# A change to a kernel

A Trainium2 kernel in raw Bass for eight cores. Each change is traced through the code before it is run; then its result is given, and at the end why.

## The inputs

From the reference program:

~~~python
D_MODEL = 1024
BATCH = 1
SEQ = 2048
DEPTH = 1
N_MIXERS = 2
ATTN_HEADS = 16
ATTN_KV_HEADS = 2
ATTN_HEAD_DIM = 64
WINDOW = 128
BLOCK = 128
ATTN_QKV_WIDTH = (ATTN_HEADS + 2 * ATTN_KV_HEADS) * ATTN_HEAD_DIM
MLSTM_HEADS = 8
MLSTM_QK_DIM = 64
MLSTM_V_DIM = 128
CHUNK = 64
MLSTM_IN_WIDTH = MLSTM_HEADS * (2 * MLSTM_QK_DIM + 2 * MLSTM_V_DIM) + 2 * MLSTM_HEADS
D_FF = 2816
CONV_WIDTH = 3
PLE_DIM = 256
LN_EPS = 1e-5
ALPHA = (2.0 * DEPTH) ** 0.25
BETA = (8.0 * DEPTH) ** -0.25
kernel_name = "hybrid_swa_sink_mlstm_convffn_deepnorm"
N_ATTN_LAYERS = _n_layers_of(0)
N_MLSTM_LAYERS = _n_layers_of(1)
_drawn_inputs = setup_inputs
def setup_inputs(seed: int = 0) -> dict:
    key = jax.random.key(seed)
    ks = jax.random.split(key, 24)
    nrm = lambda k, shape: jax.random.normal(k, shape, jnp.float32)
    NA, NM = N_ATTN_LAYERS, N_MLSTM_LAYERS
    f_bias = jnp.broadcast_to(jnp.linspace(3.0, 6.0, MLSTM_HEADS, dtype=jnp.float32), (NM, MLSTM_HEADS))
    mlstm_b_gates = jnp.concatenate(
        [0.1 * nrm(ks[8], (NM, MLSTM_HEADS)), f_bias + 0.1 * nrm(ks[9], (NM, MLSTM_HEADS))], axis=-1)
    return {
        "x": nrm(ks[0], (BATCH, SEQ, D_MODEL)),
        "p": nrm(ks[1], (DEPTH, BATCH, SEQ, PLE_DIM)),
        "attn_w_qkv": nrm(ks[2], (NA, D_MODEL, ATTN_QKV_WIDTH)) * D_MODEL ** -0.5,
        "attn_b_qkv": 0.02 * nrm(ks[3], (NA, ATTN_QKV_WIDTH)),
        "attn_sinks": 0.5 * nrm(ks[4], (NA, ATTN_HEADS)),
        "attn_w_o": nrm(ks[5], (NA, ATTN_HEADS * ATTN_HEAD_DIM, D_MODEL)) * (ATTN_HEADS * ATTN_HEAD_DIM) ** -0.5 * BETA,
        "mlstm_w_in": nrm(ks[6], (NM, D_MODEL, MLSTM_IN_WIDTH)) * D_MODEL ** -0.5,
        "mlstm_b_gates": mlstm_b_gates,
        "mlstm_w_out": nrm(ks[7], (NM, MLSTM_HEADS * MLSTM_V_DIM, D_MODEL)) * (MLSTM_HEADS * MLSTM_V_DIM) ** -0.5 * BETA,
        "ln1_g": 1.0 + 0.02 * nrm(ks[10], (DEPTH, D_MODEL)),
        "ln1_b": 0.02 * nrm(ks[11], (DEPTH, D_MODEL)),
        "ffn_w_up": nrm(ks[12], (DEPTH, D_MODEL, 2 * D_FF)) * D_MODEL ** -0.5,
        "ffn_conv_w": nrm(ks[13], (DEPTH, CONV_WIDTH, 2 * D_FF)) * CONV_WIDTH ** -0.5,
        "ffn_conv_b": 0.02 * nrm(ks[14], (DEPTH, 2 * D_FF)),
        "ffn_w_down": nrm(ks[15], (DEPTH, D_FF, D_MODEL)) * D_FF ** -0.5 * BETA,
        "ple_w": nrm(ks[16], (DEPTH, PLE_DIM, D_MODEL)) * PLE_DIM ** -0.5,
        "ple_gate_w": nrm(ks[17], (DEPTH, D_MODEL, D_MODEL)) * D_MODEL ** -0.5,
        "ple_gate_b": 0.02 * nrm(ks[18], (DEPTH, D_MODEL)),
        "ln2_g": 1.0 + 0.02 * nrm(ks[19], (DEPTH, D_MODEL)),
        "ln2_b": 0.02 * nrm(ks[20], (DEPTH, D_MODEL)),
    }
def setup_inputs(seed=0):
    import zlib
    import numpy as np
    out = dict(_drawn_inputs(seed))
    spreads = {}
    factors = {'attn_b_qkv': 5.879,
     'attn_sinks': 5.822,
     'ln1_g': 2.987,
     'ln1_b': 2.894,
     'ffn_conv_b': 6.984,
     'ple_gate_b': 64.0,
     'ln2_g': 8.07,
     'ln2_b': 8.379}
    for name, (base, spread) in spreads.items():
        noise = np.random.default_rng([zlib.crc32(name.encode()), seed]).standard_normal(out[name].shape)
        drawn = base * np.exp(spread * noise) if base else spread * noise
        out[name] = __import__('jax').numpy.asarray(drawn.astype(out[name].dtype))
    for name, factor in factors.items():
        out[name] = (out[name] * factor).astype(out[name].dtype)
    return out
~~~

## The kernel

This version passes the check below. Parts that the changes do not touch are left out, as marked.

~~~python
from contextlib import ExitStack
import numpy as np
import concourse.bass as bass
from concourse import mybir
F32 = mybir.dt.float32
F32R = mybir.dt.float32r
ALU = mybir.AluOpType
ACT = mybir.ActivationFunctionType
P = 128
CORES = 8
SEQ, D = 2048, 1024
HEADS, KV, HD = 16, 2, 64
PAIRS = HEADS // KV
FF, PLE = 2816, 256
WINDOW, CONV = 128, 3
KT = D // P
NF = FF // P
HALF = 512
TOK = SEQ // CORES
TB = TOK // P
HALO = CONV - 1
NQ = HALO + TOK
NK = WINDOW + NQ
HK = HALO + P
HR = HALO * PAIRS
# ... lines 26 to 30 left out
ORDER = ([("k", 0), ("q", 0), ("v", 0)] + [("q", j) for j in range(1, PAIRS)] + [("p", 0)]
# ... lines 32 to 34 left out
UNIT = {name: u for u, name in enumerate(ORDER)}
EARLY = 3
RAW = 6
SPLIT = 6
# ... lines 39 to 45 left out
C_BK = C_BQ + PAIRS
C_BV = C_BK + 1
C_END = C_BV + 1
# ... lines 49 to 51 left out
T_END = T_REAL + 1
H_DIST = 0
# ... lines 54 to 56 left out
H_END = H_SINK + KV
Z_PARTS = [(0, 4), (4, 6), (6, 7), (7, 8)]
ZN_PARTS = [(0, 1), (1, 4), (4, 7), (7, 8)]
# ... lines 60 to 65 left out
def build(nc, xT, pT_in, w_qkv, w_o, w_ple, w_gate, w_up, w_down, columns, tables, halo_tables, sinks,
# ... lines 67 to 70 left out
    with ExitStack() as ctx:
# ... lines 72 to 81 left out
        def new(name, shape, dt=F32):
            return nc.alloc_sbuf_tensor_at(name, shape, dt, offset=room(size(shape)))
        def share(*tensors):
            place = room(max(sum(size(s) for _, s, _ in ts) for ts in tensors))
            made = []
            for ts in tensors:
                o = place
                for name, shape, dt in ts:
                    made.append(nc.alloc_sbuf_tensor_at(name, shape, dt, offset=o))
                    o += size(shape)
            return made
        raw = [new(f"raw{i}", [P, 1024]) for i in range(RAW)]
        split = [[new(f"w{i}{part}", [P, 1024], F32R) for part in ("h", "l")] for i in range(SPLIT)]
        x_raw = new("x_raw", [P, KT, NK])
        xh, xl, x1h, x1l = share([("xh", [P, KT, NK], F32R), ("xl", [P, KT, NK], F32R)],
                                 [("x1h", [P, KT, NQ], F32R), ("x1l", [P, KT, NQ], F32R)])
        qh, ql, g2_b, b2_b, gelu0, gelu1, acth0, acth1, acth2, acth3, actl0, actl1, actl2, actl3, tap0, tap1 = share(
            [("qh", [P, PAIRS, NQ], F32R), ("ql", [P, PAIRS, NQ], F32R)],
            [("g2_b", [P, D], F32), ("b2_b", [P, D], F32)] + [(f"gelu{i}", [P, TOK], F32) for i in range(2)]
            + [(f"act{part}{i}", [P, TOK], F32R) for part in "hl" for i in range(ACTS)]
# ... lines 102 to 108 stand in the diff
        gelu, tap = (gelu0, gelu1), (tap0, tap1)
        ks = [new(f"k{part}", [P, NK], F32R) for part in ("h", "l")]
# ... lines 111 to 117 stand in the diff
        g1_b, b1_b, gate_bb = new("g1_b", [P, D]), new("b1_b", [P, D]), new("gate_bb", [P, D])
        cols, table = new("cols", [P, C_END]), new("table", [P, T_END])
        hal = new("hal", [P, H_END])
# ... lines 121 to 127 stand in the diff
        hsink, hm, hbias, hsmx, hesink, hden, hrden = (
            new(n, [P, KV]) for n in ("hsink", "hm", "hbias", "hsmx", "hesink", "hden", "hrden"))
        hmean, hvar = new("hmean", [P, HALO]), new("hvar", [P, HALO])
        hz, hsq = new("hz", [P, KT, HALO]), new("hsq", [P, KT, HALO])
        mhalf = new("mhalf", [P, HALO])
        stats, mv = new("stats", [P, TB, KT, 6]), new("mv", [P, TB, 2])
        rstd, shift = new("rstd", [P, TB, 1]), new("shift", [P, TB, 1])
        bank = [ctx.enter_context(nc.psum_tensor(f"bank{i}", [P, HALF], F32)) for i in range(8)]
        def sem(name):
            return ctx.enter_context(nc.semaphore(name))
        raw_in = [sem(f"raw_in{i}") for i in range(RAW)]
        early_in = [[sem(f"early_in{u}{i}") for i in range(2)] for u in range(EARLY)]
        early_hi, early_lo = sem("early_hi"), [sem("early_lo0"), sem("early_lo1")]
        x_in = [sem(f"x_in{i}") for i in range(KT)]
        cols_in, table_in, sinks_in, hal_in, p_in = (sem("cols_in"), sem("table_in"), sem("sinks_in"), sem("hal_in"),
                                                 sem("p_in"))
        rows1_in, rows2_in = sem("rows1_in"), sem("rows2_in")
        w_hi, w_lo_gp, w_lo_ve, w_used = sem("w_hi"), sem("w_lo_gp"), sem("w_lo_ve"), sem("w_used")
        const_ok, ident_ok, ones_ok = sem("const_ok"), sem("ident_ok"), sem("ones_ok")
        x_hi, x_lo, p_hi, p_lo = sem("x_hi"), sem("x_lo"), sem("p_hi"), sem("p_lo")
# ... lines 148 to 156 stand in the diff
        ple_ps, ple_ok = sem("ple_ps"), sem("ple_ok")
        z_ok, z_turned, z_read, ln1_ok, zn_ve, zn_act = sem("z_ok"), sem("z_turned"), sem("z_read"), sem("ln1_ok"), sem("zn_ve"), \
            sem("zn_act")
        x1_turned, x1_sum, x1_hi, x1_lo = sem("x1_turned"), sem("x1_sum"), sem("x1_hi"), sem("x1_lo")
        ln1_var, ln1_rstd, ln2_var, ln2_rstd, hz_var, hz_rstd = (sem("ln1_var"), sem("ln1_rstd"), sem("ln2_var"),
                                                                 sem("ln2_rstd"), sem("hz_var"), sem("hz_rstd"))
        hz_ps, hz_mean, hz_sq, hz_sum, hz_hi, hz_lo = (sem("hz_ps"), sem("hz_mean"), sem("hz_sq"), sem("hz_sum"), sem("hz_hi"),
                                                        sem("hz_lo"))
        gate_ps, gate_sum, gate_sig, resid, rows1_ok = (sem("gate_ps"), sem("gate_sum"), sem("gate_sig"), sem("resid"),
                                                        sem("rows1_ok"))
# ... lines 167 to 174 stand in the diff
            end = end or n + 1
            if n == KT - 1:
                return bank[B_O[0]][:, b * P:(b + 1) * P]
            return bank[rows_bank(b, n // 4)][:, n % 4 * P:(n % 4 + end - n) * P]
        def q_bank(j):
            return bank[B_Q[(j + 1) % 2]]
# ... lines 181 to 184 left out
        def low_done(u):
            return (w_lo_ve, lows_before(u + 1, True)) if low_on_vector(u) else (w_lo_gp, lows_before(u + 1, False))
        def blocks(w):
            return w[:, :].rearrange("p (k m) -> p k m", k=KT)
        def f32(ap):
            return ap.bitcast(F32)
        block = ctx.enter_context(nc.Block())
        @block.sync
        def _(sp):
            def load(u):
# ... lines 195 to 198 left out
                elif u >= RAW:
                    sp.wait_ge(*low_done(u - RAW))
                sp.dma_start(raw[u % RAW][:, :], weights[kind](i)).then_inc(raw_in[u % RAW], 16)
            def load_early(u, i):
                kind, n = ORDER[u]
                sp.dma_start(raw[u][:, i * HALF:(i + 1) * HALF],
                             weights[kind](n)[:, i * HALF:(i + 1) * HALF]).then_inc(early_in[u][i], 16)
# ... lines 206 to 231 left out
            for b, half, done, count in ((0, 1, y_ve, 1), (0, 0, y_gp, 1), (1, 0, y_ve, 2), (1, 1, y_ve, 3)):
                sp.wait_ge(done, count)
                sp.dma_start(out[b, :, half * HALF:(half + 1) * HALF],
                             y[:, b, half * HALF:(half + 1) * HALF]).then_inc(stored, 16)
            sp.wait_ge(stored, 16 * 2 * TB)
        @block.tensor
        def _(pe):
            def mm3(o, a, b, start, stop):
                pe.matmul(o, a[0], b[0], start=start, stop=False, skip_group_check=True)
                pe.matmul(o, a[0], b[1], start=False, stop=False, skip_group_check=True)
                return pe.matmul(o, a[1], b[0], start=False, stop=stop, skip_group_check=True)
            def stationary(u, o, x, x_ready=None):
                if u >= EARLY:
                    pe.wait_ge(*low_done(u))
                w = split[u % SPLIT]
                for k in range(KT):
                    if u < EARLY and k % (KT // 2) == 0:
                        pe.wait_ge(early_lo[k * 2 // KT], u + 1)
                    if x_ready == x_lo:
                        pe.wait_ge(x_lo, k + 1)
                    if x_ready == o_lo and k == PAIRS - 1:
                        pe.wait_ge(o_lo, PAIRS)
                    last = mm3(o, [blocks(w[i])[:, k, :] for i in range(2)], [x[i](k) for i in range(2)],
                               k == 0, k == KT - 1)
# ... lines 256 to 267 stand in the diff
                if j >= 1:
                    pe.wait_ge(logits_ok, TB * j)
                for b in range(TB):
                    for n, (a, e) in enumerate(((0, 0), (0, 1), (1, 0))):
                        for h in range(KV):
                            last = pe.matmul(bank[B_QK[h]][:, b * 2 * P:(b + 1) * 2 * P],
                                             qs[a][h * HD:(h + 1) * HD, j, HALO + b * P:HALO + (b + 1) * P],
                                             ks[e][h * HD:(h + 1) * HD, HALO + b * P:HALO + (b + 2) * P],
                                             start=n == 0, stop=n == 2, skip_group_check=True)
                last.then_inc(qk_ps, 1)
            def turn_v():
# ... lines 279 to 286 stand in the diff
                    if j >= 1:
                        pe.wait_ge(probT_ok[b], j)
                    for kt in range(2):
                        for h in range(KV):
                            last = pe.transpose(bank[B_PT[b]][:, (2 * kt + h) * P:(2 * kt + h + 1) * P],
                                                prob[:, b, h, kt * P:(kt + 1) * P], ident[:, :])
# ... lines 293 to 320 stand in the diff
                last.then_inc(h_qk, 1)
# ... lines 322 to 355 stand in the diff
            def keep_warm(n):
                for _ in range(n):
                    pe.matmul(bank[B_O[1]][:, 0:P], ones[:, :], ones[:, :], start=True, stop=True, skip_group_check=True)
            def project_o(n):
# ... lines 360 to 365 stand in the diff
            def turn_z(n):
                pe.wait_ge(z_ok, n + 1)
                if n == Z_PARTS[1][1]:
                    pe.wait_ge(z_read, 2)
                for b in range(TB):
# ... lines 371 to 375 left out
            def turn_x1(k):
                if k == 1:
                    pe.wait_ge(ple_ok, 2 * TB - 1)
# ... lines 379 to 385 left out
            def halo_mean(src):
                pe.matmul(bank[B_HALO][:, 0:KT * HALO], ones[:, :], src, start=True, stop=True,
                          skip_group_check=True).then_inc(hz_ps, 1)
            def gates(k):
                u = UNIT["g", k]
                pe.wait_ge(*low_done(u))
# ... lines 392 to 412 left out
            def down(f):
                pe.wait_ge(*low_done(UNIT["d", f]))
# ... lines 415 to 420 left out
                last.then_inc(w_used, 1)
            def down_last():
                def wait_for(f):
                    pe.wait_ge(*low_done(UNIT["d", f]))
# ... lines 425 to 431 left out
                for half in range(2):
                    for f in range(NF - LATE, NF):
                        last = down_part(f, 1, half)
                    last.then_inc(down_ps, 1)
# ... lines 436 to 468 stand in the diff
                    turn_z(n - 1)
            embed(1, 0, 0)
            turn_z(KT - 1)
            embed(1, 0, 1)
# ... lines 473 to 477 left out
            for k in range(KT):
# ... lines 479 to 481 left out
                if k == 0:
                    pe.wait_ge(ple_ok, 2 * TB)
# ... lines 484 to 495 left out
        def _(sc):
            def copy(o, i):
                return sc.activation(o, i, ACT.Copy)
            def high(kind, i):
                u = UNIT[kind, i]
                sc.wait_ge(raw_in[u % RAW], 16 * (u // RAW + (u % RAW >= EARLY)))
                if u >= SPLIT:
                    sc.wait_ge(w_used, u - SPLIT + 1)
                copy(split[u % SPLIT][0][:, :], raw[u % RAW][:, :]).then_inc(w_hi, 1)
            def x_high(k):
                sc.wait_ge(x_in[k], 16)
                copy(xh[:, k, :], x_raw[:, k, :]).then_inc(x_hi, 1)
            def q_high(j):
                sc.wait_ge(q_sum, j + 1)
                copy(qh[:, j, :], q_bank(j)[:, 0:NQ]).then_inc(q_hi, 1)
            def exps(j):
                for b in range(TB):
                    sc.wait_ge(logits_ok, j * TB + b + 1)
                    for h in range(KV):
# ... lines 515 to 523 stand in the diff
                    sc.activation(hprob[0:HR, h, :], hprob[0:HR, h, :], ACT.Exp, scale=hal[0:HR, H_SLOPE + h:H_SLOPE + h + 1],
                                  bias=hbias[0:HR, h:h + 1], accum_out=hden[0:HR, h:h + 1])
                sc.activation(hesink[0:HR, :], hsmx[0:HR, :], ACT.Exp).then_inc(h_exp, 1)
            def prob_out(j):
# ... lines 528 to 543 stand in the diff
                copy(split[u][0][:, s], raw[u][:, s]).then_inc(early_hi, 1)
            sc.wait_ge(ones_ok, 1)
            sc.activation(hesink[0:HR, :], ones[0:HR, 0:KV], ACT.Exp)
            for k in range(KT):
# ... lines 548 to 551 left out
            high_early(1, 1)
            sc.wait_ge(k_sum, 1)
            copy(ks[0][:, :], bank[B_Q[0]][:, 0:NK]).then_inc(k_hi, 1)
            high_early(2, 0)
# ... lines 556 to 593 stand in the diff
            for k in range(3):
                high("g", k)
            for b in range(TB):
                ple_out(1, b)
            sc.wait_ge(ln1_ok, 1)
            def normalise_z(part):
                n, end = ZN_PARTS[part]
                if part == len(ZN_PARTS) - 1:
                    sc.wait_ge(zn_ve, part + 1)
                sc.activation(zn[:, 1, n * P:end * P], z_rows(1, n, end), ACT.Identity, scale=rstd[:, 1, :],
                              bias=shift[:, 1, :]).then_inc(zn_act, 1)
            normalise_z(0)
            normalise_z(1)
            for k in range(KT):
                sc.wait_ge(x1_sum, k + 1)
                copy(x1h[:, k, HALO:NQ], bank[B_X1[k % 2]][:, 0:TOK]).then_inc(x1_hi, 1)
# ... lines 610 to 613 left out
                if k == KT - 2:
                    sc.wait_ge(hz_sum, 1)
                    copy(x1h[:, :, 0:HALO], hz[:, :, :]).then_inc(hz_hi, 1)
# ... lines 617 to 625 left out
            def new_tap(kind, a, f, free, done):
# ... lines 627 to 630 left out
                sc.activation(tap[a][:, :], up_bank(kind, f)[:, HALO:NQ], ACT.Identity, scale=cols[:, c + 2:c + 3],
                              bias=cols[:, c + 3:c + 4]).then_inc(done, 1)
# ... lines 633 to 652 left out
            sc.activation(y[:, 0, 0:HALF], bank[rows_bank(0, 0)][:, :], ACT.Identity, scale=rstd[:, 0, :],
                          bias=shift[:, 0, :]).then_inc(y_act, 1)
        @block.vector
        def _(ve):
            def own():
                ve.drain()
            def low(kind, i):
# ... lines 660 to 662 left out
                ve.tensor_tensor(w[1][:, :], raw[u % RAW][:, :], f32(w[0][:, :]), ALU.subtract).then_inc(w_lo_ve, 1)
            def low_early(u, i):
                s = slice(i * HALF, (i + 1) * HALF)
                ve.wait_ge(early_hi, 2 * u + i + 1)
                ve.tensor_tensor(split[u][1][:, s], raw[u][:, s], f32(split[u][0][:, s]), ALU.subtract).then_inc(early_lo[i], 1)
            def add_q(j):
                ve.wait_ge(*used("q", j))
                ve.tensor_scalar(q_bank(j)[:, 0:NQ], q_bank(j)[:, 0:NQ], table[:, T_QS + j:T_QS + j + 1],
                                 bqs[:, j:j + 1], ALU.mult, ALU.add).then_inc(q_sum, 1)
            def low_q(j):
                ve.wait_ge(q_hi, j + 1)
                ve.tensor_tensor(ql[:, j, :], q_bank(j)[:, 0:NQ], f32(qh[:, j, :]), ALU.subtract).then_inc(q_lo, 1)
            def logits(j):
                ve.wait_ge(qk_ps, j + 1)
                if j >= 1:
                    ve.wait_ge(prob_turned, TB * j)
                for b in range(TB):
                    for h in range(KV):
                        last = ve.tensor_tensor_reduce(prob[:, b, h, :], bank[B_QK[h]][:, b * 2 * P:(b + 1) * 2 * P],
                                                       table[:, T_DIST + b * 2 * P:T_DIST + (b + 1) * 2 * P],
# ... lines 683 to 714 stand in the diff
                ve.tensor_tensor(xl[:, k, :], x_raw[:, k, :], f32(xh[:, k, :]), ALU.subtract).then_inc(x_lo, 1)
                if k == 0:
                    low_early(0, 0)
            low_early(1, 0)
            ve.wait_ge(cols_in, 16)
            ve.wait_ge(*used("k", 0))
            ve.tensor_scalar(bank[B_Q[0]][:, 0:NK], bank[B_Q[0]][:, 0:NK], cols[:, C_BK:C_BK + 1], None,
                             ALU.add).then_inc(k_sum, 1)
# ... lines 723 to 725 left out
            ve.tensor_tensor(ks[1][:, :], bank[B_Q[0]][:, 0:NK], f32(ks[0][:, :]), ALU.subtract).then_inc(k_lo, 1)
# ... lines 727 to 729 left out
            low_q(0)
            ve.wait_ge(sinks_in, 16)
            ve.wait_ge(hal_in, 16)
            ve.tensor_scalar(nsink_b[:, :, :], sink_b[:, :, :], -1.0, None, ALU.mult)
# ... lines 734 to 791 stand in the diff
                for b in range(TB):
                    for n in range(first, end):
                        last = ln_stats(b, n, z_rows(b, n))
                return last
# ... lines 796 to 799 left out
            for n in range(KT):
                if n in (KT - 2, KT - 1):
                    first, end = Z_PARTS[n - KT + 2]
                    ve.wait_ge(z_turned, end)
                    ln1_stats(first, end).then_inc(z_read, 1)
                ve.wait_ge(*used("o", n))
                ve.scalar_tensor_tensor(x_raw[:, n, NK - NQ:NK], x_raw[:, n, NK - NQ:NK], ALPHA, bank[B_O[n % 2]][:, 0:NQ],
                                        ALU.mult, ALU.add).then_inc(z_ok, 1)
                if n % 2 == 0 and n + 3 < KT:
                    low("o", n + 3)
                if n == 1:
                    ve.wait_ge(rows1_in, 16 * 3)
                    ve.tensor_scalar(g1_b[:, :], g1_b[:, :], ALPHA, None, ALU.mult)
                    ve.tensor_scalar(b1_b[:, :], b1_b[:, :], ALPHA, None, ALU.mult).then_inc(rows1_ok, 1)
                if n == 5:
                    low("g", 1)
            for n, end in Z_PARTS[2:]:
                ve.wait_ge(z_turned, end)
# ... lines 818 to 825 left out
            def normalise_z(part):
                n, end = ZN_PARTS[part]
# ... lines 828 to 940 left out
        def _(gp):
            gp.memset(ones[:, :], 1.0 / D).then_inc(ones_ok, 1)
            gp.memset(ident[:, :], 0.0).then_inc(const_ok, 1)
# ... lines 944 to 946 left out
            last.then_inc(hq_zero, 1)
# ... lines 948 to 950 left out
            def lows(first, end):
                for u in range(first, end):
                    if not low_on_vector(u):
                        w = split[u % SPLIT]
                        gp.wait_ge(w_hi, u + 1 - EARLY)
                        gp.tensor_tensor(w[1][:, :], raw[u % RAW][:, :], f32(w[0][:, :]), ALU.subtract).then_inc(w_lo_gp, 1)
            def inverse_deviation(o, var):
                gp.tensor_scalar(o, var, EPS, None, ALU.add)
                gp.drain()
                return gp.tensor_tensor(o, o, mhalf[:, 0:o.shape[-1]], ALU.pow)
            for u in range(EARLY):
                gp.wait_ge(early_hi, 2 * u + 2)
# ... lines 963 to 971 stand in the diff
                return ap.unsqueeze(2).to_broadcast([P, KT, HALO])
            def per_token(ap):
                return ap.unsqueeze(1).to_broadcast([P, KT, HALO])
            lows(UNIT["g", 3], UNIT["g", 5])
# ... lines 976 to 978 left out
            gp.tensor_tensor(hsq[:, :, :], hz[:, :, :], hz[:, :, :], ALU.mult).then_inc(hz_sq, 1)
# ... lines 980 to 989 left out
            gp.tensor_scalar(hz[:, :, :], hz[:, :, :], table[:, T_REAL:T_REAL + 1], None, ALU.mult).then_inc(hz_sum, 1)
            gp.wait_ge(rows1_ok, 1)
            lows(UNIT["ug", 0], UNIT["ug", 2])
            for b in range(TB):
# ... lines 994 to 997 left out
                gp.tensor_tensor(y[:, b, :], y[:, b, :], b1_b[:, :], ALU.add).then_inc(resid, 1)
# ... lines 999 to 1009 left out
def halo_and_tokens(a, core, before):
    first = core * TOK - before
# ... lines 1012 to 1051 left out
        bq.transpose(0, 2, 1).reshape(P, PAIRS), bkv.T], axis=1)
# ... lines 1053 to 1065 left out
    for core in range(CORES):
# ... lines 1067 to 1079 left out
~~~

## The check

Each version is built for the chip and then run in the instruction-level simulator with its race detector on. The run must end, and the outputs must be finite and agree with the reference within bounds. A version can fail by a data race, a semaphore race, a deadlock, NaN or inf, wrong values, a read of memory that it has not written, or a refusal by the build. The simulator fills memory that was never written with NaN and refuses most reads of bytes that still belong to an earlier tile.

## Change 1, to the kernel above

~~~diff
--- before.py
+++ after.py
@@ -102,7 +102,7 @@
             + [(f"tap{i}", [P, TOK], F32) for i in range(2)])
         oh, ol, zn, gate = share([("oh", [P, PAIRS, NQ], F32R), ("ol", [P, PAIRS, NQ], F32R)],
                                  [("zn", [P, TB, D], F32), ("gate", [P, TB, D], F32)])
-        prob, probT, y = share([("prob", [P, TB, KV, 2 * P], F32), ("probT", [P, TB, 2, KV, P], F32)],
+        prob, probT, y = share([("prob", [P, TB, KV, 2 * P], F32), ("probT", [P, 2 * TB, KV, P], F32)],
                                [("y", [P, TB, D], F32)])
         xs, x1s, qs, os_ = (xh, xl), (x1h, x1l), (qh, ql), (oh, ol)
         acts = ((acth0, actl0), (acth1, actl1), (acth2, actl2), (acth3, actl3))
@@ -111,7 +111,6 @@
         v_tmp = new("v_tmp", [P, NK])
         v = new("v", [P, TB + 1, P])
         v_first = new("v_first", [P, P])
-        o_tok = new("o_tok", [P, TB, KV * HD])
         ple = new("ple", [P, TB, D])
         p_raw = new("p_raw", [P, 2, TOK])
         ps_ = [new(f"p{part}", [P, 2, TOK], F32R) for part in ("h", "l")]
@@ -121,7 +120,9 @@
         ident, ones = new("ident", [P, P]), new("ones", [P, P])
         sink_b, nsink_b = new("sink_b", [P, KV, PAIRS]), new("nsink_b", [P, KV, PAIRS])
         bqs = new("bqs", [P, PAIRS])
-        negm, smx, esink, den, rden = (new(n, [P, 2, TB, KV]) for n in ("negm", "smx", "esink", "den", "rden"))
+        negm, esink, den = (new(n, [P, 2, TB, KV]) for n in ("negm", "esink", "den"))
+        rden = new("rden", [P, 2, TB, KV, HD])
+        rdenT = new("rdenT", [P, TOK])
         hprob, hprobT, hprobT_first = new("hprob", [P, KV, HK]), new("hprobT", [P, KV, HR]), new("hprobT_first", [P, KV, HR])
         hqs = [new(f"hq{part}", [P, P], F32R) for part in ("h", "l")]
         ho = new("ho", [P, KV * HD])
@@ -148,9 +149,10 @@
         k_sum, k_hi, k_lo = sem("k_sum"), sem("k_hi"), sem("k_lo")
         v_sum, v_turned, v_ok = sem("v_sum"), sem("v_turned"), sem("v_ok")
         q_sum, q_hi, q_lo = sem("q_sum"), sem("q_hi"), sem("q_lo")
-        qk_ps, logits_ok, sink_arg, exps_ok = sem("qk_ps"), sem("logits_ok"), sem("sink_arg"), sem("exps_ok")
+        qk_ps, logits_ok, exps_ok, rden_ok = sem("qk_ps"), sem("logits_ok"), sem("exps_ok"), sem("rden_ok")
         esink_ok, prob_turned, probT_ok = sem("esink_ok"), sem("prob_turned"), [sem("probT_ok0"), sem("probT_ok1")]
-        pv_ps, o_ok, o_turned, o_hi, o_lo = sem("pv_ps"), sem("o_ok"), sem("o_turned"), sem("o_hi"), sem("o_lo")
+        pv_ps, rden_turned, rdenT_ok, o_ok, o_hi, o_lo = (sem("pv_ps"), sem("rden_turned"), sem("rdenT_ok"), sem("o_ok"),
+                                                          sem("o_hi"), sem("o_lo"))
         hq_zero, hq_ok = sem("hq_zero"), sem("hq_ok")
         h_qk, h_max, h_exp, h_turned, h_probT = sem("h_qk"), sem("h_max"), sem("h_exp"), sem("h_turned"), sem("h_probT")
         h_pv, h_o, h_oT, h_hi, h_lo = sem("h_pv"), sem("h_o"), sem("h_oT"), sem("h_hi"), sem("h_lo")
@@ -167,8 +169,9 @@
         tapg_ok, tapu_ok, convg_ok, gelu_ok = sem("tapg_ok"), sem("tapu_ok"), sem("convg_ok"), sem("gelu_ok")
         prod_ok, act_hi, act_lo, down_ps = sem("prod_ok"), sem("act_hi"), sem("act_lo"), sem("down_ps")
         ln2_ok, y_act, y_ve, y_gp, stored = sem("ln2_ok"), sem("y_act"), sem("y_ve"), sem("y_gp"), sem("stored")
-        B_Q, B_QK, B_PT, B_PV, B_OT = (0, 1), (2, 3), (4, 5), 6, 7
-        B_O, B_X1, B_PLE, B_HALO = (0, 1), (1, 2), (2, 3), 3
+        B_Q, B_QK, B_PT, B_PV, B_V, B_VT = (0, 1), (2, 3), (4, 5), (6, 7), 6, 7
+        B_H, B_HS = 0, (0, 6)
+        B_O, B_X1, B_PLE, B_HALO = (0, 1), (1, 2), ((1, 1), (2, 3)), 3
         def rows_bank(b, half):
             return 4 + 2 * half + b
         def z_rows(b, n, end=None):
@@ -256,12 +259,22 @@
                 last.then_inc(w_used, 1)
             def tokens(x, first, n):
                 return [lambda k, i=i: x[i][:, k, first:first + n] for i in range(2)]
-            def project_q(j):
-                if j == 1:
-                    pe.wait_ge(k_lo, 1)
-                if j >= 2:
-                    pe.wait_ge(q_lo, j - 1)
-                stationary(UNIT["q", j], q_bank(j)[:, 0:NQ], tokens(xs, NK - NQ, NQ))
+            def project_q(j, first, end):
+                if first == 0:
+                    if j == 1:
+                        pe.wait_ge(k_lo, 1)
+                    if j >= 2:
+                        pe.wait_ge(q_lo, j - 1)
+                    if j >= 1:
+                        pe.wait_ge(*low_done(UNIT["q", j]))
+                if j == 0:
+                    return stationary(UNIT["q", 0], q_bank(0)[:, 0:NQ], tokens(xs, NK - NQ, NQ))
+                x, w = tokens(xs, NK - NQ, NQ), split[UNIT["q", j] % SPLIT]
+                for k in range(first, end):
+                    last = mm3(q_bank(j)[:, 0:NQ], [blocks(w[i])[:, k, :] for i in range(2)], [x[i](k) for i in range(2)],
+                               k == 0, k == KT - 1)
+                if end == KT:
+                    last.then_inc(w_used, 1)
             def scores(j):
                 pe.wait_ge(q_lo, j + 1)
                 pe.wait_ge(k_lo, 1)
@@ -279,8 +292,8 @@
                 pe.wait_ge(v_sum, 1)
                 pe.wait_ge(ident_ok, 1)
                 for i in range(TB + 1):
-                    pe.transpose(bank[B_OT][:, i * P:(i + 1) * P], v_tmp[:, HALO + i * P:HALO + (i + 1) * P], ident[:, :])
-                pe.transpose(bank[B_OT][0:HALO, HALF - P:HALF], v_tmp[:, 0:HALO], ident[:, :]).then_inc(v_turned, 1)
+                    pe.transpose(bank[B_VT][:, i * P:(i + 1) * P], v_tmp[:, HALO + i * P:HALO + (i + 1) * P], ident[:, :])
+                pe.transpose(bank[B_VT][0:HALO, HALF - P:HALF], v_tmp[:, 0:HALO], ident[:, :]).then_inc(v_turned, 1)
             def turn_prob(j):
                 for b in range(TB):
                     pe.wait_ge(exps_ok, j * TB + b + 1)
@@ -293,28 +306,29 @@
                     last.then_inc(prob_turned, 1)
             def weigh_v(j):
                 pe.wait_ge(v_ok, 1)
-                if j >= 1:
-                    pe.wait_ge(o_ok, j)
+                pe.wait_ge(rdenT_ok, j + 1)
                 for b in range(TB):
                     pe.wait_ge(probT_ok[b], j + 1)
+                for t, first, end in ((1, 0, TOK), (0, 0, P), (2, P, TOK)):
+                    slots = slice(1, 3) if t == 1 else slice(t * 3 // 2, t * 3 // 2 + 1)
                     for h in range(KV):
-                        for kt in range(2):
-                            last = pe.matmul(bank[B_PV][:, (b * KV + h) * HD:(b * KV + h + 1) * HD],
-                                             probT[:, b, kt, h, :], v[:, b + kt, h * HD:(h + 1) * HD],
-                                             start=kt == 0, stop=kt == 1, skip_group_check=True)
+                        last = pe.matmul(bank[B_PV[j % 2]][h * HD:(h + 1) * HD, first:end], v[:, t, h * HD:(h + 1) * HD],
+                                         probT[:, slots, h, :], start=t == 1, stop=t == 2, skip_group_check=True)
                 last.then_inc(pv_ps, 1)
-            def turn_o(j):
-                pe.wait_ge(o_ok, j + 1)
-                if j >= 1:
-                    pe.wait_ge(o_lo, j)
+            def turn_rden(j):
+                pe.wait_ge(rden_ok, j + 1)
+                if j >= 2:
+                    pe.wait_ge(o_lo, j - 1)
                 for b in range(TB):
-                    last = pe.transpose(bank[B_OT][:, b * P:(b + 1) * P], o_tok[:, b, :], ident[:, :])
-                last.then_inc(o_turned, 1)
+                    last = pe.transpose(bank[B_PV[j % 2]][:, TOK + b * P:TOK + (b + 1) * P],
+                                        rden[:, j % 2, b].rearrange("p h d -> p (h d)"), ident[:, :])
+                last.then_inc(rden_turned, 1)
             def halo_scores():
                 pe.wait_ge(hq_ok, 1)
+                pe.wait_ge(o_lo, PAIRS - 3)
                 for n, (a, e) in enumerate(((0, 0), (0, 1), (1, 0))):
                     for h in range(KV):
-                        last = pe.matmul(bank[B_Q[h]][:, 0:HK],
+                        last = pe.matmul(bank[B_HS[h]][:, 0:HK],
                                          hqs[a][h * HD:(h + 1) * HD, :],
                                          ks[e][h * HD:(h + 1) * HD, 0:HK],
                                          start=n == 0, stop=n == 2, skip_group_check=True)
@@ -322,34 +336,32 @@
             def halo_turn_prob():
                 pe.wait_ge(h_exp, 1)
                 for h in range(KV):
-                    pe.transpose(bank[B_Q[0]][:, h * HR:(h + 1) * HR], hprob[0:HR, h, HALO:HK], ident[0:HR, 0:HR])
+                    pe.transpose(bank[B_H][:, h * HR:(h + 1) * HR], hprob[0:HR, h, HALO:HK], ident[0:HR, 0:HR])
                 for h in range(KV):
-                    last = pe.transpose(bank[B_Q[0]][0:HALO, (KV + h) * HR:(KV + h + 1) * HR], hprob[0:HR, h, 0:HALO],
+                    last = pe.transpose(bank[B_H][0:HALO, (KV + h) * HR:(KV + h + 1) * HR], hprob[0:HR, h, 0:HALO],
                                         ident[0:HR, 0:HR])
                 last.then_inc(h_turned, 1)
             def halo_weigh_v():
                 pe.wait_ge(h_probT, 1)
                 for h in range(KV):
                     s = slice(h * HD, (h + 1) * HD)
-                    pe.matmul(bank[B_Q[1]][0:HR, s], hprobT[:, h, :], v[:, 0, s], start=True, stop=False,
+                    pe.matmul(bank[B_H][0:HR, TOK + h * HD:TOK + (h + 1) * HD], hprobT[:, h, :], v[:, 0, s], start=True, stop=False,
                               skip_group_check=True)
-                    last = pe.matmul(bank[B_Q[1]][0:HR, s], hprobT_first[0:HALO, h, :], v_first[0:HALO, s],
+                    last = pe.matmul(bank[B_H][0:HR, TOK + h * HD:TOK + (h + 1) * HD], hprobT_first[0:HALO, h, :], v_first[0:HALO, s],
                                      start=False, stop=True, skip_group_check=True)
                 last.then_inc(h_pv, 1)
             def halo_turn_o():
                 pe.wait_ge(h_o, 1)
-                pe.transpose(bank[B_Q[0]][:, 0:HR], ho[0:HR, :], ident[0:HR, 0:HR]).then_inc(h_oT, 1)
+                pe.transpose(bank[B_H][:, 0:HR], ho[0:HR, :], ident[0:HR, 0:HR]).then_inc(h_oT, 1)
             def embed(i, b, k):
                 u = UNIT["p", i]
                 if (b, k) == (0, 0):
                     pe.wait_ge(*low_done(u))
                     pe.wait_ge(p_lo, 1)
-                if k == 0 and i == 0:
-                    pe.wait_ge(logits_ok, TB * PAIRS)
-                elif k == 0:
-                    pe.wait_ge(ple_ok, b + 1)
+                if k == 0 and (i, b) != (0, 0):
+                    pe.wait_ge(ple_ok, 1 if i == 0 else 2)
                 w = split[u % SPLIT]
-                last = mm3(bank[B_PLE[b]][:, :], [ps_[e][:, k, b * P:(b + 1) * P] for e in range(2)],
+                last = mm3(bank[B_PLE[i][b]][:, :], [ps_[e][:, k, b * P:(b + 1) * P] for e in range(2)],
                            [w[e][:, k * HALF:(k + 1) * HALF] for e in range(2)], k == 0, k == 1)
                 if k == 1:
                     last.then_inc(w_used if b == TB - 1 else ple_ps, 1)
@@ -360,6 +372,8 @@
                 if n == 0:
                     pe.wait_ge(h_lo, 1)
                     pe.wait_ge(o_lo, PAIRS - 1)
+                if n == 1:
+                    pe.wait_ge(ple_ok, TB)
                 if n >= 2:
                     pe.wait_ge(z_ok, n - 1)
                 stationary(UNIT["o", n], bank[B_O[n % 2]][:, 0:NQ], tokens(os_, 0, NQ), o_lo)
@@ -436,33 +450,36 @@
             pe.wait_ge(ones_ok, 1)
             keep_warm(WARM_START)
             stationary(UNIT["k", 0], bank[B_Q[0]][:, 0:NK], tokens(xs, 0, NK), x_lo)
-            project_q(0)
-            stationary(UNIT["v", 0], bank[B_PV][:, 0:NK], tokens(xs, 0, NK))
+            project_q(0, 0, KT)
+            stationary(UNIT["v", 0], bank[B_V][:, 0:NK], tokens(xs, 0, NK))
+            project_q(1, 0, KT // 2)
             for j in range(PAIRS - 1):
                 scores(j)
                 if j == 0:
                     turn_v()
-                if j >= 2:
-                    turn_o(j - 2)
-                project_q(j + 1)
+                if j >= 1:
+                    turn_rden(j - 1)
+                project_q(j + 1, KT // 2, KT)
                 if j >= 1:
                     weigh_v(j - 1)
+                if j + 2 < PAIRS:
+                    project_q(j + 2, 0, KT // 2)
+                else:
+                    for k in range(2):
+                        embed(0, 0, k)
+                    halo_scores()
                 turn_prob(j)
             scores(PAIRS - 1)
-            halo_scores()
-            turn_o(PAIRS - 3)
+            turn_rden(PAIRS - 2)
+            embed(0, 1, 0)
+            halo_turn_prob()
             weigh_v(PAIRS - 2)
-            for k in range(2):
-                embed(0, 0, k)
+            halo_weigh_v()
             turn_prob(PAIRS - 1)
-            halo_turn_prob()
-            turn_o(PAIRS - 2)
-            halo_weigh_v()
+            halo_turn_o()
+            turn_rden(PAIRS - 1)
+            embed(0, 1, 1)
             weigh_v(PAIRS - 1)
-            halo_turn_o()
-            for k in range(2):
-                embed(0, 1, k)
-            turn_o(PAIRS - 1)
             for n in range(KT):
                 project_o(n)
                 if n >= 1:
@@ -515,9 +532,16 @@
                         last = sc.activation(prob[:, b, h, :], prob[:, b, h, :], ACT.Exp, scale=-1.0,
                                              bias=negm[:, j % 2, b, h:h + 1], accum_out=den[:, j % 2, b, h:h + 1])
                     last.then_inc(exps_ok, 1)
+            def rden_out(j):
+                sc.wait_ge(rden_turned, j + 1)
+                if j >= 1:
+                    sc.wait_ge(o_ok, j)
+                copy(rdenT[:, :], bank[B_PV[j % 2]][:, TOK:2 * TOK]).then_inc(rdenT_ok, 1)
             def exp_sink(j):
-                sc.wait_ge(sink_arg, j + 1)
-                sc.activation(esink[:, j % 2], smx[:, j % 2], ACT.Exp).then_inc(esink_ok, 1)
+                for h in range(KV):
+                    last = sc.activation(esink[:, j % 2, :, h:h + 1], negm[:, j % 2, :, h:h + 1], ACT.Exp,
+                                         bias=sink_b[:, h, j:j + 1])
+                last.then_inc(esink_ok, 1)
             def halo_exps():
                 sc.wait_ge(h_max, 1)
                 for h in range(KV):
@@ -528,16 +552,16 @@
                 sc.wait_ge(prob_turned, j * TB + 1)
                 if j >= 1:
                     sc.wait_ge(pv_ps, j)
-                copy(probT[:, 0].rearrange("p a h q -> p (a h q)"), bank[B_PT[0]][:, :]).then_inc(probT_ok[0], 1)
+                copy(probT[:, 0:2].rearrange("p a h q -> p (a h q)"), bank[B_PT[0]][:, :]).then_inc(probT_ok[0], 1)
             def o_high(j):
-                sc.wait_ge(o_turned, j + 1)
-                copy(oh[:, j, HALO:NQ], bank[B_OT][:, 0:TOK]).then_inc(o_hi, 1)
+                sc.wait_ge(o_ok, j + 1)
+                copy(oh[:, j, HALO:NQ], bank[B_PV[j % 2]][:, 0:TOK]).then_inc(o_hi, 1)
             def ple_out(i, b):
                 if b == 0:
                     sc.wait_ge(ple_ps, i + 1)
                 else:
                     sc.wait_ge(*used("p", i))
-                copy(ple[:, b, i * HALF:(i + 1) * HALF], bank[B_PLE[b]][:, :]).then_inc(ple_ok, 1)
+                copy(ple[:, b, i * HALF:(i + 1) * HALF], bank[B_PLE[i][b]][:, :]).then_inc(ple_ok, 1)
             def high_early(u, i):
                 sc.wait_ge(early_in[u][i], 16)
                 s = slice(i * HALF, (i + 1) * HALF)
@@ -556,38 +580,41 @@
             high_early(2, 1)
             q_high(0)
             high("q", 1)
+            high("q", 2)
+            sc.wait_ge(v_turned, 1)
+            copy(v[:, :, :].rearrange("p t d -> p (t d)"), bank[B_VT][:, 0:HALF - P])
+            copy(v_first[0:HALO, :], bank[B_VT][0:HALO, HALF - P:HALF]).then_inc(v_ok, 1)
             for j in range(PAIRS):
                 if j >= 1:
                     prob_out(j - 1)
-                if j + 2 < PAIRS:
-                    high("q", j + 2)
-                elif j + 2 == PAIRS:
+                if j >= 2:
+                    o_high(j - 2)
+                if j >= 1:
+                    rden_out(j - 1)
+                if j == PAIRS - 1:
+                    halo_exps()
+                exps(j)
+                if j + 1 < PAIRS:
+                    q_high(j + 1)
+                exp_sink(j)
+                if j + 3 < PAIRS:
+                    high("q", j + 3)
+                elif j + 3 == PAIRS:
                     high("p", 0)
                 else:
-                    high("o", 0)
-                    high("o", 1)
-                if j == 0:
-                    sc.wait_ge(v_turned, 1)
-                    copy(v[:, :, :].rearrange("p t d -> p (t d)"), bank[B_OT][:, 0:HALF - P])
-                    copy(v_first[0:HALO, :], bank[B_OT][0:HALO, HALF - P:HALF]).then_inc(v_ok, 1)
+                    high("o", j + 2 - PAIRS)
                 if j == 1:
                     sc.wait_ge(p_in, 16)
                     copy(ps_[0][:, :, :], p_raw[:, :, :]).then_inc(p_hi, 1)
-                exps(j)
-                if j >= 2:
-                    o_high(j - 2)
-                if j == PAIRS - 1:
-                    halo_exps()
-                exp_sink(j)
-                if j + 1 < PAIRS:
-                    q_high(j + 1)
+                if j == PAIRS - 2:
+                    ple_out(0, 0)
             prob_out(PAIRS - 1)
             o_high(PAIRS - 2)
+            rden_out(PAIRS - 1)
             sc.wait_ge(h_oT, 1)
-            copy(oh[:, :, 0:HALO], bank[B_Q[0]][:, 0:HR].rearrange("p (t j) -> p j t", t=HALO)).then_inc(h_hi, 1)
+            copy(oh[:, :, 0:HALO], bank[B_H][:, 0:HR].rearrange("p (t j) -> p j t", t=HALO)).then_inc(h_hi, 1)
             o_high(PAIRS - 1)
-            for b in range(TB):
-                ple_out(0, b)
+            ple_out(0, 1)
             for n in range(2, KT):
                 high("o", n)
             high("p", 1)
@@ -683,32 +710,24 @@
                                                        -SLOPES[h * PAIRS + j], nsink_b[:, h, j:j + 1],
                                                        ALU.add, ALU.min, negm[:, j % 2, b, h:h + 1])
                     last.then_inc(logits_ok, 1)
-                own()
-                ve.tensor_tensor(smx[:, j % 2], negm[:, j % 2],
-                                 sink_b[:, :, j].unsqueeze(1).to_broadcast([P, TB, KV]), ALU.add).then_inc(sink_arg, 1)
             def inverse(j):
                 ve.wait_ge(exps_ok, TB * (j + 1))
                 ve.wait_ge(esink_ok, j + 1)
                 ve.tensor_tensor(den[:, j % 2], den[:, j % 2], esink[:, j % 2], ALU.add)
                 own()
-                ve.reciprocal(rden[:, j % 2], den[:, j % 2])
-                own()
+                ve.reciprocal(rden[:, j % 2], den[:, j % 2].unsqueeze(3).to_broadcast([P, TB, KV, HD])).then_inc(rden_ok, 1)
             def prob_out(j):
                 ve.wait_ge(prob_turned, j * TB + 2)
                 if j >= 1:
                     ve.wait_ge(pv_ps, j)
-                ve.tensor_copy(probT[:, 1].rearrange("p a h q -> p (a h q)"), bank[B_PT[1]][:, :]).then_inc(probT_ok[1], 1)
-            def normalise(j):
+                ve.tensor_copy(probT[:, 2:4].rearrange("p a h q -> p (a h q)"), bank[B_PT[1]][:, :]).then_inc(probT_ok[1], 1)
+            def divide_o(j):
+                pv = bank[B_PV[j % 2]]
                 ve.wait_ge(pv_ps, j + 1)
-                if j >= 1:
-                    ve.wait_ge(o_turned, j)
-                ve.tensor_tensor(o_tok[:, :, :].rearrange("p b (h d) -> p (b h) d", h=KV),
-                                 bank[B_PV][:, 0:TB * KV * HD].rearrange("p (c d) -> p c d", d=HD),
-                                 rden[:, j % 2].rearrange("p b h -> p (b h)").unsqueeze(2).to_broadcast([P, TB * KV, HD]),
-                                 ALU.mult).then_inc(o_ok, 1)
+                ve.tensor_tensor(pv[:, 0:TOK], pv[:, 0:TOK], rdenT[:, :], ALU.mult).then_inc(o_ok, 1)
             def low_o(j):
                 ve.wait_ge(o_hi, j + 1)
-                ve.tensor_tensor(ol[:, j, HALO:NQ], bank[B_OT][:, 0:TOK], f32(oh[:, j, HALO:NQ]),
+                ve.tensor_tensor(ol[:, j, HALO:NQ], bank[B_PV[j % 2]][:, 0:TOK], f32(oh[:, j, HALO:NQ]),
                                  ALU.subtract).then_inc(o_lo, 1)
             for k in range(KT):
                 ve.wait_ge(x_hi, k + 1)
@@ -734,58 +753,58 @@
             ve.tensor_tensor(hsink[0:HR, :], hal[0:HR, H_SINK:H_SINK + KV], hal[0:HR, H_INV:H_INV + KV], ALU.mult)
             own()
             ve.wait_ge(*used("v", 0))
-            ve.tensor_scalar(v_tmp[:, :], bank[B_PV][:, 0:NK], cols[:, C_BV:C_BV + 1], None, ALU.add).then_inc(v_sum, 1)
+            ve.tensor_scalar(v_tmp[:, :], bank[B_V][:, 0:NK], cols[:, C_BV:C_BV + 1], None, ALU.add).then_inc(v_sum, 1)
             for j in range(PAIRS):
                 if j >= 1:
                     prob_out(j - 1)
                 logits(j)
                 if j + 1 < PAIRS:
                     add_q(j + 1)
+                if j >= 2:
+                    low_o(j - 2)
+                if j + 1 < PAIRS:
+                    low_q(j + 1)
+                if j == PAIRS - 2:
+                    ve.wait_ge(hq_zero, 1)
+                    own()
+                    for i in range(2):
+                        last = ve.tensor_copy(hqs[i][:, 0:HR].rearrange("d (t j) -> d j t", t=HALO), f32(qs[i][:, :, 0:HALO]))
+                    last.then_inc(hq_ok, 1)
                 if j == PAIRS - 1:
+                    ve.wait_ge(h_turned, 1)
+                    ve.tensor_copy(hprobT[:, :, :].rearrange("p h r -> p (h r)"), bank[B_H][:, 0:KV * HR])
+                    ve.tensor_copy(hprobT_first[0:HALO, :, :].rearrange("p h r -> p (h r)"),
+                                   bank[B_H][0:HALO, KV * HR:2 * KV * HR]).then_inc(h_probT, 1)
+                inverse(j)
+                if j >= 1:
+                    divide_o(j - 1)
+                if j == PAIRS - 2:
                     ve.wait_ge(h_qk, 1)
                     for h in range(KV):
-                        ve.tensor_tensor_reduce(hprob[0:HR, h, :], bank[B_Q[h]][0:HR, 0:HK], hal[0:HR, H_DIST:H_DIST + HK],
+                        ve.tensor_tensor_reduce(hprob[0:HR, h, :], bank[B_HS[h]][0:HR, 0:HK], hal[0:HR, H_DIST:H_DIST + HK],
                                                 1.0, hsink[0:HR, h:h + 1], ALU.add, ALU.max, hm[0:HR, h:h + 1])
                     own()
                     ve.scalar_tensor_tensor(hbias[0:HR, :], hm[0:HR, :], -1.0, hal[0:HR, H_SLOPE:H_SLOPE + KV],
                                             ALU.mult, ALU.mult)
                     own()
                     ve.tensor_tensor(hsmx[0:HR, :], hal[0:HR, H_SINK:H_SINK + KV], hbias[0:HR, :], ALU.add).then_inc(h_max, 1)
-                if j >= 2:
-                    low_o(j - 2)
-                if j >= 1:
-                    inverse(j - 1)
-                if j + 1 < PAIRS:
-                    low_q(j + 1)
-                if j + 1 == PAIRS - 1:
-                    ve.wait_ge(hq_zero, 1)
-                    own()
-                    for i in range(2):
-                        last = ve.tensor_copy(hqs[i][:, 0:HR].rearrange("d (t j) -> d j t", t=HALO), f32(qs[i][:, :, 0:HALO]))
-                    last.then_inc(hq_ok, 1)
-                if j >= 1:
-                    normalise(j - 1)
-            ve.wait_ge(h_turned, 1)
-            ve.tensor_copy(hprobT[:, :, :].rearrange("p h r -> p (h r)"), bank[B_Q[0]][:, 0:KV * HR])
-            ve.tensor_copy(hprobT_first[0:HALO, :, :].rearrange("p h r -> p (h r)"),
-                           bank[B_Q[0]][0:HALO, KV * HR:2 * KV * HR]).then_inc(h_probT, 1)
-            prob_out(PAIRS - 1)
-            low_o(PAIRS - 2)
             ve.wait_ge(h_exp, 1)
             ve.tensor_tensor(hden[0:HR, :], hden[0:HR, :], hesink[0:HR, :], ALU.add)
             own()
             ve.reciprocal(hrden[0:HR, :], hden[0:HR, :])
-            inverse(PAIRS - 1)
+            own()
             ve.wait_ge(h_pv, 1)
             ve.tensor_tensor(ho[0:HR, :].rearrange("r (h d) -> r h d", h=KV),
-                             bank[B_Q[1]][0:HR, 0:KV * HD].rearrange("r (h d) -> r h d", h=KV),
+                             bank[B_H][0:HR, TOK:TOK + KV * HD].rearrange("r (h d) -> r h d", h=KV),
                              hrden[0:HR, :].unsqueeze(2).to_broadcast([HR, KV, HD]), ALU.mult).then_inc(h_o, 1)
-            normalise(PAIRS - 1)
+            prob_out(PAIRS - 1)
+            low_o(PAIRS - 2)
             ve.wait_ge(h_hi, 1)
-            ve.tensor_tensor(ol[:, :, 0:HALO], bank[B_Q[0]][:, 0:HR].rearrange("p (t j) -> p j t", t=HALO),
+            ve.tensor_tensor(ol[:, :, 0:HALO], bank[B_H][:, 0:HR].rearrange("p (t j) -> p j t", t=HALO),
                              f32(oh[:, :, 0:HALO]), ALU.subtract).then_inc(h_lo, 1)
+            divide_o(PAIRS - 1)
+            low_o(PAIRS - 1)
             low("o", 1)
-            low_o(PAIRS - 1)
             def ln_stats(b, part, src):
                 return ve.bn_stats(stats[:, b, part, :], src)
             def ln1_stats(first, end):
@@ -963,9 +982,14 @@
                 gp.tensor_tensor(split[u][1][:, HALF:], raw[u][:, HALF:], f32(split[u][0][:, HALF:]),
                                  ALU.subtract).then_inc(early_lo[1], 1)
             lows(EARLY, UNIT["q", 3])
-            gp.wait_ge(p_hi, 1)
-            gp.tensor_tensor(ps_[1][:, :, :], p_raw[:, :, :], f32(ps_[0][:, :, :]), ALU.subtract).then_inc(p_lo, 1)
-            lows(UNIT["q", 3], UNIT["g", 3])
+            for j in range(PAIRS - 2):
+                gp.wait_ge(rden_ok, j + 1)
+                lows(UNIT["q", 3] + j, UNIT["q", 4] + j)
+                if j == 1:
+                    gp.wait_ge(p_hi, 1)
+                    gp.tensor_tensor(ps_[1][:, :, :], p_raw[:, :, :], f32(ps_[0][:, :, :]), ALU.subtract).then_inc(p_lo, 1)
+            gp.wait_ge(h_max, 1)
+            lows(UNIT["o", 0], UNIT["g", 3])
             gp.wait_ge(ln1_var, 1)
             inverse_deviation(rstd[:, :, 0], mv[:, :, 1]).then_inc(ln1_rstd, 1)
             def per_block(ap):
~~~

### Trace

**1. Hunks in order.**
- `probT` becomes [P, 2·TB, KV, P]. `o_tok` and `smx` go. `rden` grows to [P,2,TB,KV,HD], and `rdenT` [P,TOK] is new.
- Semaphores `rden_ok`, `rden_turned`, `rdenT_ok` are new. `sink_arg` and `o_turned` go.
- Banks: PV alternates 6/7; V is 6, VT 7; halo uses 0, halo scores 0 and 6; PLE half 0 uses bank 1.
- PE: `project_q` is split in halves; `weigh_v` gives transposed output; `turn_rden` replaces `turn_o`; halo and embed work moves.
- Scalar: `rden_out`, a new `exp_sink`, reordered loop.
- Vector: `inverse` broadcasts, `divide_o` works in place, halo work moves.
- GpSimd: lows are paced by `rden_ok` and `h_max`.

**2. Space and shapes.** `rden` is 2·2·2·64·4 = 2048 B and `rdenT` 1024 B. `o_tok` gives back 1024 B, and `smx` with the old `rden` 64 B. Growth is 1984 B; the total cannot be formed, and growth is small. `reciprocal` has three free dims, with a step-0 source of the same shape.

**3. Does `weigh_v` pair blocks correctly?** The slot is 2b+kt and the v block is b+kt. t=1 uses slots 1 and 2 (b0/kt1, b1/kt0), 256 columns into 0:256. t=0 uses slot 0 into 0:128. t=2 uses slot 3 (2·3//2) into 128:256. This matches. M=64 lands at partitions 0 or 64. Each head's `start=True` clears bits in its own two quadrants, and t=0 and t=2 then add. The t=0 columns end without `stop`; the Trainium skill says `last_mm` has no effect, and group checks are skipped.

**4. Does the start flag damage the transposed `rden` in columns 256:512 of the bank?** Only bits are cleared, not data. `pe.wait_ge(rdenT_ok, j + 1)` also puts the scalar copy before the first matmul. The layout is (h d) × token, the same as the PV output, so `divide_o` multiplies matching elements. It has one PSUM and one SBUF input.

**5. The sink term.** The old value was exp(negm + sink). The new one is `activation(esink[..h], negm[..h], Exp, bias=sink_b[:, h, j:j+1])`, the same value. `sink_b` arrives through `sinks_in`, which vector waits for before `logits(0)`; scalar has passed `logits_ok`. The `own()` that vanished protected vector's own read of `negm`, which is gone too. `logits(j+2)` rewrites `negm` after `inverse(j)` waited `esink_ok`.

**6. Buffer reuse.** `rden[j%2]` is rewritten by `inverse(j+2)`, after `divide_o(j)` waited `pv_ps` j+1, which follows `turn_rden(j)` and its copy. `rdenT` is rewritten by `rden_out(j)` after `o_ok` ≥ j. `den` gets a drain between add and reciprocal. `probT` halves wait `pv_ps` ≥ j.

**7. PV banks.** `turn_rden(0)` in bank 6 follows `v_sum`. `turn_rden(1)` in bank 7 follows `weigh_v(0)`, which waited `v_ok`. `turn_rden(2)` waits `o_lo` ≥ 1, and `turn_rden(7)` waits `o_lo` ≥ 6, so `low_o(5)` has read bank 7.

**8. Split projections.** `project_q(1)` enters bank 0 after `k_lo`. `project_q(3)`, first half, waits `q_lo` ≥ 2, so `low_q(1)` has read bank 0. Scores and transposes between the halves go to other banks, so the accumulation bits survive. `w_used` still rises in unit order: q7 ends in trip 6 and p0 ends at `embed(0,1,1)`.

**9. Deadlock, first trips.** GpSimd's low q3 waits `rden_ok` 1, and PE needs q3 only at the end of trip 1. `inverse(0)` needs `exps(0)`, `exp_sink(0)` and, before it, `low_q(1)`. `q_high(1)` runs after `exps(0)`, and `project_q(1)` ends in PE trip 0. It closes. Trip 1: `turn_rden(0)`, `rden_out(0)`, `weigh_v(0)`, `divide_o(0)` form a chain without a cycle. `p_hi` is reached by scalar in trip 1, after `high("q", 4)`. Trip 2: `o_high(0)` waits `o_ok` 1, supplied in vector trip 1.

**10. Deadlock, last trips.** Low p0 waits `rden_ok` 6 and `high("p",0)` is in scalar trip 5, so `embed(0,0)` in PE trip 6 can run. `halo_scores` waits `hq_ok` (vector trip 6) and `o_lo` 5 (`low_o(4)`, the same trip). Vector reaches `h_qk` after `divide_o(5)`, whose `weigh_v(5)` precedes `halo_scores`. `embed(0,1,0)` waits `ple_ok` 1, from scalar trip 6. `h_exp`, `h_turned`, `h_probT`, `h_pv`, `h_o`, `h_oT` follow one another; `rden_out(7)` needs `turn_rden(7)`, after `halo_turn_o`, whose `h_o` precedes vector's `prob_out(7)`. `h_hi` then releases vector before `divide_o(7)`. No cycle.

**11. Banks 0 and 1 at the end.** `q_bank(7)` is bank 0; `halo_scores` follows `hq_ok`, after `low_q(7)`. `embed(0,0)` in bank 1 follows `scores(6)`, which waited `q_lo` 7. `project_o(0)` waits `h_lo`, and `project_o(1)` waits `ple_ok` 2. The two halo heads sit on different row tiles and use different banks.

**12. Is bank 6 free when `turn_rden(6)` writes it?** `halo_scores` puts head 1 in `B_HS[1]` = 6, columns 0:130, and vector reads it after `h_qk`. Vector's `inverse(6)` raises `rden_ok` to 7 *before* that read. PE's waits between `halo_scores` and `turn_rden(6)` are `exps_ok` 14, `probT_ok` 6, `q_lo` 8, `logits_ok` 14, `rden_ok` 7 and `o_lo` 5. None follows the halo read. The bytes are disjoint (256:512 against 0:130), but bank and quadrant are the same. By the Trainium skill's PSUM page, two engines on one bank × quadrant collide only when they access it at the same time. This is an unguarded ordering.

**13. Can they overlap in time?** After `halo_scores`, PE still has eight fp32 transposes and twelve score matmuls of 256 columns before `turn_rden(6)`. By then `hq_ok` has passed, so vector has only the `inverse(6)` work, one 256-column multiply and two 130-column reads. The `exps(6)` that `inverse` needs are already done, since `q_high(7)` came after them. The read should end well before the write. `weigh_v(6)`, which does overwrite columns 0:130, stands behind `halo_turn_prob` and its `h_exp` wait.

**14. Weighing.** Values, shapes, counts and progress close. The riskiest new access is the `rden` transpose into bank 6 beside the halo read. No semaphore closes it, only disjoint columns and about twenty PE instructions of distance. A detector that orders whole banks would report a race there; one that goes by bytes and by actual simultaneous bank use would not. The forecast leans narrowly to a pass, with a bank conflict as the alternative.

Verdict before the run: it passes the check (chance of passing: 57 in 100).

### Result

The version failed with a data race.

~~~text
PsumBankConflict: PSUM bank conflict (core 0): PE WRITE(bank6) and the earlier DVE READ(bank6) both use PSUM bank 6, partitions 0-31, and nothing orders them: the earlier instruction is DVE instruction #125 and engine PE is only synchronized with DVE instructions through #121.
Prior Instruction I-3826 : DVE TENSOR_TENSOR_REDUCE_ADD_MAX out=[dt.float32@hprob_120_set+130:[[260, 16], [1, 130]], dt.float32@hm_127_set+1:[[2, 16], [1, 1]]] in=[dt.float32@bank6_set:[[512, 16], [1, 130]], dt.float32@hal_109_set:[[136, 16], [1, 130]], dt.float32@hsink_126_set+1:[[2, 16], [1, 1]], 1] isa_opcode=174 verify=True op_name=TENSOR_TENSOR_REDUCE_ADD_MAX rd1_en=True subdim=0 shape=CustomDveShape.TTSS imm2=0.0 row=2 perf_max=0 stateful=False 
Current Instruction I-955 :  PE Matmult wait:S[o_lo]>=5 out=[dt.float32@bank6_set+256:[[512, 128], [1, 128]]] in=[dt.float32@ident_110_set:[[128, 128], [1, 128]], dt.float32@rden_118_set:[[512, 128], [1, 128]]] start_tensor_calc=True stop_tensor_calc=True is_transpose=True tile_size=(128, 128) tile_position=(0, 0) 
~~~

## Trying a fix

Step 12 found it: I-955 is `turn_rden(6)` on bank6+256, waiting only `o_lo` 5, and I-3826 is head 1's `hprob` read, DVE #125 against #121. `h_max` orders them; moving `turn_rden` after `halo_turn_prob` would deadlock, because `halo_exps` follows `rden_out(6)`.

~~~diff
--- before.py
+++ after.py
@@ -471,4 +471,5 @@
                 turn_prob(j)
             scores(PAIRS - 1)
+            pe.wait_ge(h_max, 1)
             turn_rden(PAIRS - 2)
             embed(0, 1, 0)
~~~

`h_max` rises on vector after both halo score reads, so the transpose into bank 6 is ordered behind them. Vector reaches it through `divide_o(5)` and `h_qk`, supplied by `weigh_v(5)` and `halo_scores`, both already issued, so no cycle appears. No space or count changes. The remaining risk is a second fault that this one hid, in the tail of the attention or where left-out lines reuse its buffers. Chance of passing: 85 in 100.

The patched version passed the check.

The run confirms that a wait on `h_max` orders the pair and brings no deadlock; the patched version was not run on a chip. The patch cures the fault, giving up overlap of `turn_rden(6)` with the halo reads. Halo reads ahead of `inverse(6)`, under `rden_ok` 7, look possible, untested. `o_lo` 5 is the only wait that the message prints on I-955; `turn_rden(6)` also waits `rden_ok` 7 before it, which does not follow the halo reads either.

## Why change 1 failed

The deciding rule, on the Trainium skill's PSUM page, is that PSUM needs a semaphore guard by bank × quadrant, not by address. In the first kernel the two heads' halo scores lay in banks 0 and 1, and PE's next writes there stood behind `h_exp` and `h_probT`.

A chip is exposed too: the page says that simultaneous access raises `PSUM_COLLISION` and can corrupt the read. Whether the two would overlap there was not run.

The trace in hindsight. Step 12 reached the pair. Its list of waits leaves out only the `exps_ok` 13 of `turn_prob(6)`, which `exps_ok` 14 covers, and the `k_lo` 1 of `scores(7)`, long since met, so its finding that none follows the halo read is right. Step 13 then went wrong with "The read should end well before the write", and step 14 carried it to a pass.

The eight transposes and twelve matmuls are counted correctly, but they measure distance from `halo_scores`. The wait that matters is `rden_ok` 7. If vector is late, PE leaves that wait while vector still has `divide_o(5)` and both halo reads ahead, so the guaranteed distance is nothing. The order `inverse(j)`, `divide_o(j - 1)`, `ve.wait_ge(h_qk, 1)` shows this.

Step 14 weighed a detector that goes by bytes and simultaneous use. Disjoint columns close nothing, and elapsed instructions are not an ordering. The patched version's pass showed no second fault.

To carry over. When a change moves a temporary into a PSUM bank that another stage uses, find a wait on the next writer's engine, at or before its first write to the same bank and quadrant, that can be met only after another engine's last read of the temporary. Disjoint columns or intervening instructions do not replace it.
